# A change to a kernel

A Trainium2 kernel in Tile. Each change is traced through the code before it is run; then its result is given, and at the end why.

## The inputs

From the reference program:

~~~python
D_MODEL = 1024
BATCH = 1
SEQ = 4096
DEPTH = 1
DEC_BATCH = 8
DEC_SEQ = 4
PAST_LEN = 16384
PAGE_SIZE = 128
N_GROUPS = 4
GROUP_W = D_MODEL // N_GROUPS
MIX_W = N_GROUPS * GROUP_W
N_IN_BLOCKS = 12
IN_W = N_IN_BLOCKS * GROUP_W
SSM_CH = 16
SSM_GROUPS = GROUP_W // SSM_CH
SSM_STATE = 64
CONV_K = 3
HEAD_DIM = 64
SB_HEADS = GROUP_W // HEAD_DIM
SB_BIAS_INIT = -6.0
MEM_HEADS = 4
MEM_HEAD_DIM = GROUP_W // MEM_HEADS
N_MEM = 256
Q_BLOCK = 128
EPS = 1e-6
DT_MIN = 1e-3
DT_MAX = 1e-1
kernel_name = "hymba_s5_conv_stickbreak_mem_step"
~~~

The reference program's inputs, by name, type and shape:

~~~text
x_prompt: float32 [1, 4096, 1024]
x_sample: float32 [8, 4, 1024]
cache_sb_k: float32 [1280, 1, 128, 4, 64]
cache_sb_v: float32 [1280, 1, 128, 4, 64]
state_ssm_re: float32 [8, 1, 16, 64]
state_ssm_im: float32 [8, 1, 16, 64]
state_conv: float32 [8, 1, 2, 256]
cache_mem_k: float32 [8, 1, 256, 4, 64]
cache_mem_v: float32 [8, 1, 256, 4, 64]
page_table: int32 [8, 128]
mem_prompt: float32 [1, 256, 1024]
norm_g: float32 [1, 1024]
w_in: float32 [1, 1024, 3072]
w_out: float32 [1, 1024, 1024]
group_norm_g: float32 [1, 4, 256]
ssm_lambda_re: float32 [1, 16, 64]
ssm_lambda_im: float32 [1, 16, 64]
ssm_b_re: float32 [1, 16, 64, 16]
ssm_b_im: float32 [1, 16, 64, 16]
ssm_c_re: float32 [1, 16, 16, 64]
ssm_c_im: float32 [1, 16, 16, 64]
ssm_log_dt: float32 [1, 16]
ssm_d: float32 [1, 256]
ssm_w_glu: float32 [1, 256, 256]
conv_w: float32 [1, 3, 256]
sb_bias: float32 [1, 4]
w_mem_kv: float32 [1, 1024, 512]
final_norm_g: float32 [1024]
~~~

## The kernel

This version passes the check below. Parts that the changes do not touch are left out, as marked.

~~~python
import math
from contextlib import ExitStack
import concourse.bass as bass
import concourse.tile as tile
from concourse import mybir
from concourse._compat import with_exitstack
# ... lines 7 to 12 stand in the diff
PSUM = bass.MemoryType.PSUM
DRAM = bass.MemoryType.DRAM
SEQ, DM, GW = 4096, 1024, 256
KT = DM // 128
CH = 512
NCH = SEQ // CH
EPS = 1e-6
A_U, A_G, B_B, B_C, B_X, B_G, C_Q, C_K, C_V, C_G, M_Q, M_G = range(12)
def dap(ap, off, dims):
    return bass.AP(tensor=ap.tensor, offset=ap.offset + off, ap=dims)
@with_exitstack
def hymba_kernel(ctx: ExitStack, tc: tile.TileContext, x_p, x_s, cache_k, cache_v, s_re, s_im, s_conv,
# ... lines 25 to 31 left out
    mm, tr = nc.tensor.matmul, nc.tensor.transpose
    V, S, P, SP = nc.vector, nc.scalar, nc.gpsimd, nc.sync
    def act(out, in_, f=AF.Copy, **kw):
        return S.activation(out, in_, f, **kw)
    def tt(eng, out, a, b, op):
        return eng.tensor_tensor(out=out, in0=a, in1=b, op=op)
    cst = ctx.enter_context(tc.tile_pool(name="cst", bufs=1))
    dram = ctx.enter_context(tc.tile_pool(name="dram", bufs=1, space=DRAM))
    qscr = dram.tile([2, GW, SEQ], F32, name="qscr")
    kscr = dram.tile([2, GW, SEQ], F32, name="kscr")
    vscr = dram.tile([8, 2, 128, 4, 128], F32, name="vscr")
    gscr = dram.tile([GW, SEQ], F32, name="gscr")
    ascr = dram.tile([GW, SEQ], F32, name="ascr")
    mscr = [dram.tile([4, 128, 8, 128], F32, name=f"mscr{i}") for i in range(8)]
    hscr = dram.tile([32, 12 * GW], F32, name="hscr")
    yscr = dram.tile([8, 4, GW], F32, name="yscr")
    cscr = dram.tile([8, 6, GW], F32, name="cscr")
    PW = 5 * 128 + 2 * 129
    pack_d = dram.tile([128, 16, PW], F32, name="pack_d")
    ident = cst.tile([128, 128], F32, name="ident")
# ... lines 52 to 58 left out
    b4 = cst.tile([128, 4], F32, name="b4")
    nb4 = cst.tile([128, 4], F32, name="nb4")
# ... lines 61 to 64 left out
    def small_loads():
        SP.dma_start(b4, dap(sb_bias, 0, [[0, 128], [1, 4]]))
# ... lines 67 to 69 left out
    def biases():
        V.tensor_scalar(nb4, b4, -1.0, None, op0=ALU.mult)
        for h in range(4):
            V.tensor_copy(bdc[32 * h:32 * h + 32, 0:1], b4[32 * h:32 * h + 32, h:h + 1])
        V.tensor_scalar(bdc[:, 1:2], bdc[:, 0:1], -1.0, None, op0=ALU.mult)
    ycs = cst.tile([32, GW], F32, name="ycs")
    carry = cst.tile([128, 16], F32, name="carry")
    V.memset(carry, 0.0)
    bg = []
    def finish(g):
        for _ in g:
            pass
        if g in bg:
            bg.remove(g)
    def run_bg(skip=None):
        for g in list(bg):
            if g is not skip and next(g, "end") == "end":
                bg.remove(g)
    p1 = ExitStack()
    sb = p1.enter_context(tc.tile_pool(name="sb1", bufs=1))
    sx = ctx.enter_context(tc.tile_pool(name="sx", bufs=1, side="right"))
    ps = p1.enter_context(tc.tile_pool(name="ps1", bufs=1, space=PSUM))
    def ev(dt=F32, name="ev"):
        return sb.tile([128, 512], dt, tag="ev", name=name, bufs=5)
    def m4(name, shape=(128, 2, 512)):
        return sb.tile(list(shape), F32, tag="m4", name=name, bufs=5)
    def m8(name, shape=(128, 2, 1024)):
        return sb.tile(list(shape), F32, tag="m8", name=name, bufs=1)
    def trp(name="trp"):
        return ps.tile([128, 4, 128], F32, tag="tr", name=name, bufs=2)
    def msp(name="msp"):
        return ps.tile([128, 512], F32, tag="ms", name=name, bufs=2)
    ngr = sb.tile([128, DM], F32, name="ngr")
    wgl = cst.tile([128, 2, GW], F32, name="wgl")
    def consts():
        jp = ev(I32)[:, 0:128]
        P.iota(jp, pattern=[[1, 128]], base=0, channel_multiplier=-1)
        V.tensor_scalar(ident, jp, 0.0, None, op0=ALU.is_equal)
        t1 = ev()[:, 0:128]
        V.tensor_scalar(jmat, jp, 64.0, None, op0=ALU.is_equal)
# ... lines 110 to 115 left out
        tt(V, sel, ident[:, 0:33:32], ident[:, 64:97:32], ALU.add)
    def masks():
        pi = ev(I32)[:, 0:2]
        P.iota(pi[:, 0:1], pattern=[[0, 1]], base=0, channel_multiplier=1)
        pf = ev()[:, 0:5]
        pi, pj = pi[:, 0:1], pi[:, 1:2]
        V.tensor_scalar(pj, pi, 15, 2, op0=ALU.bitwise_and, op1=ALU.logical_shift_right)
        V.tensor_copy(pf[:, 0:1], pj)
        V.tensor_scalar(pj, pi, 5, None, op0=ALU.logical_shift_right)
        V.tensor_copy(pf[:, 1:2], pj)
        V.tensor_scalar(pj, pi, 3, None, op0=ALU.bitwise_and)
        V.tensor_copy(pf[:, 2:3], pj)
        V.tensor_scalar(pj, pi, 16, None, op0=ALU.bitwise_and)
# ... lines 129 to 136 left out
    def x_stats(x, n=128, then=lambda f: f()):
        ss = sb.tile([128, 4], F32, tag="ss", name="ss", bufs=4)
        for k in range(2):
            act(ev()[0:n], x[0:n, k * 512:(k + 1) * 512], AF.Square, accum_out=ss[0:n, k:k + 1])
        tt(V, ss[0:n, 0:1], ss[0:n, 0:1], ss[0:n, 1:2], ALU.add)
        V.tensor_scalar(ss[0:n, 0:1], ss[0:n, 0:1], 1.0 / DM, EPS, op0=ALU.mult, op1=ALU.add)
        tt(P, ss[0:n, 2:3], ss[0:n, 0:1], nhalf[0:n, 0:1], ALU.pow)
        then(lambda: V.scalar_tensor_tensor(x[0:n], x[0:n], ss[0:n, 2:3], ngr[0:n], op0=ALU.mult, op1=ALU.mult))
    xq = {}
    def x_tile(name="xt", dt=F32):
        return sx.tile([128, DM], dt, tag="xt", name=name, bufs=4)
# ... lines 148 to 150 left out
    def x_split(i, k4):
# ... lines 152 to 154 left out
        for k in range(4):
            tr(t[:, k, :], xs[:, (k4 * 4 + k) * 128:(k4 * 4 + k + 1) * 128], ident)
        hi = xh[:, k4 * 4:k4 * 4 + 4, 0, t0:t0 + 128]
        act(hi, t)
        tt(V, xh[:, k4 * 4:k4 * 4 + 4, 1, t0:t0 + 128], t, hi.bitcast(F32), ALU.subtract)
    def w_load(col):
        stg = sb.tile([128, KT, 128], F32, tag="stg", name="stg", bufs=2)
        SP.dma_start(stg, w_in[col // 128])
        return stg
    def w_split(stg, eng):
        whl = sb.tile([128, 2, KT, 128], F32R, tag="whl", name="whl", bufs=2)
        act(whl[:, 0], stg)
        lows.append(lambda: tt(eng, whl[:, 1], stg, whl[:, 0].bitcast(F32), ALU.subtract))
        return whl[:, 0], whl[:, 1]
    def proj(w, xh, o, t0, t1, between):
        hi, lo = w
        n = 4 if t1 - t0 > 256 else 2
        b = 4 - n
        for k in range(KT):
            mm(o[:, t0:t1], hi[:, k, :], xh[:, k, 0, t0:t1], start=(k == 0), stop=False)
            mm(o[:, t0:t1], hi[:, k, :], xh[:, k, 1, t0:t1], start=False, stop=False)
            mm(o[:, t0:t1], lo[:, k, :], xh[:, k, 0, t0:t1], start=False, stop=(k == KT - 1))
            if (k + 1) % (KT // n) == 0 and k + 1 < KT:
# ... lines 178 to 181 left out
    xsT = smpt[:, 0:256].rearrange("p (k n) -> p k n", k=KT)
    def sample_load():
        xt = x_tile()
        SP.dma_start(xt[0:32, :], x_s.rearrange("s t d -> (s t) d"))
        return xt
    def sample_x(xt):
        ti = ev(I32)[:, 0:128]
        P.iota(ti, pattern=[[0, 4], [1, 32]], base=128, channel_multiplier=-1)
        V.tensor_scalar(ti, ti, 31, None, op0=ALU.bitwise_and)
        V.tensor_scalar(rsum, ti, 0.0, None, op0=ALU.is_equal)
        x_stats(xt, 32)
    def sample_turn(xt):
        t = trp("xT")
        for k in range(KT):
            tr(t[:, k // 4, k % 4 * 32:k % 4 * 32 + 32], xt[0:32, k * 128:(k + 1) * 128], ident[0:32, 0:32])
        V.tensor_copy(smpt[:, 0:256], t[:, 0:2, :].rearrange("p a b -> p (a b)"))
    def sample_proj(stg, blk, ft):
        o = msp("sp")
        for k in range(KT):
# ... lines 201 to 204 left out
        soon.append(lambda: soon.append(lambda: soon.append(lambda: sample_sum(part, blk, ft))))
    def sample_sum(part, blk, ft):
        o = msp("ss")
        mm(o[:, 0:128], rsum, part, start=True, stop=True)
        if C_Q <= blk <= C_V:
            hq_done.append(blk)
            dst = hq[:, blk - C_Q, ft * 128:(ft + 1) * 128]
        else:
            dst = sb.tile([128, 128], F32, tag=f"r{ft + 1}", name="dst", bufs=1)
        act(dst, o[:, 0:128])
        if blk == C_Q:
            soon.append(lambda: dec_ready(ft))
        soon.append(lambda: SP.dma_start(hscr[:, blk * GW + ft * 128: blk * GW + ft * 128 + 128], dst[0:32]))
    def silu(o, then):
        sg = ev()
        act(sg, o, AF.Sigmoid)
# ... lines 221 to 224 left out
        soon.append(rest)
# ... lines 226 to 230 left out
    def merge_gen(Y, b, c, sqs):
        so = msp("so")
# ... lines 233 to 255 left out
    def split_store(o, dst, ft, tok):
        hi = ev(F32R)
        act(hi, o)
        soon.append(lambda: split_rest(o, hi, dst, ft, tok))
    def split_rest(o, hi, dst, ft, tok):
        lo = ev(F32R)
# ... lines 262 to 264 left out
    def natural_gen(f, ft, tok, dsts):
# ... lines 266 to 271 left out
        for d in dsts:
            dst = vscr[tok // 512, ft] if d is None else \
# ... lines 274 to 279 left out
        return sb.tile(list(shape), F32, name=name)
# ... lines 281 to 297 left out
        V.tensor_scalar(out, out, 1.0, None, op0=ALU.add)
        ki = kis_
        V.tensor_scalar(k, k, 127.0, None, op0=ALU.add)
        V.tensor_copy(ki, k)
        V.tensor_scalar(ki, ki, 23, None, op0=ALU.logical_shift_left)
# ... lines 303 to 316 left out
    def ssm_setup():
# ... lines 318 to 320 left out
        def T(name, n=1):
            used[0] += n
            return pad[:, used[0] - n:used[0], :].rearrange("p a b -> p (a b)")
# ... lines 324 to 358 left out
        sn, sh, cs = T("sn"), T("sh"), T("cs")
        act(sn, r, AF.Sin)
        act(sh, r, AF.Sin, scale=0.5)
# ... lines 362 to 383 left out
        V.tensor_scalar(fhi, f8, 16384.0, None, op0=ALU.mult)
# ... lines 385 to 390 left out
        bri, bir, b1, b2, bu, x1, x2 = (big[:, q, :].rearrange("p (g c) -> p g c", g=16) for q in range(7))
        for dst, top, bot in ((bri, b_re, b_im), (bir, b_im, b_re)):
# ... lines 393 to 480 left out
        return sb.tile([128, PW], F32, tag="pkt", name=name, bufs=3)
    def rotations():
        it = ev()[:, 0:129]
        P.iota(it, pattern=[[1, 129]], base=0, channel_multiplier=0, allow_small_or_imprecise_dtypes=True)
# ... lines 485 to 505 left out
    def ssm_gen(ufs, sc):
# ... lines 507 to 523 left out
        for ft in range(2):
# ... lines 525 to 537 left out
            for k in range(9):
                if pend is not None:
                    pk_, ub_, pp, kk = pend
# ... lines 541 to 561 left out
                xt = trp("xx")
# ... lines 563 to 565 left out
                cs, sn = pkt[:, 640:769], pkt[:, 769:898]
# ... lines 567 to 591 left out
        hp = msp("hp")
# ... lines 593 to 663 left out
        for hp in range(2):
            for i in range(2):
                tr(t[:, 2 * hp + i, :], mk[:, 0, i, hp * 128:(hp + 1) * 128], ident)
        for hp in range(2):
# ... lines 668 to 670 left out
    def mem_gen(mq, Y, hp):
        pts, mxs = [], []
        def scale(t):
# ... lines 674 to 684 left out
        def score(t):
# ... lines 686 to 688 left out
            mx = sb.tile([128, 8], F32, tag="mx", name="mx", bufs=4)
# ... lines 690 to 692 left out
            for h in range(2):
                act(p[:, h, :], s2[:, h * 256:(h + 1) * 256], AF.Exp, scale=0.125, bias=mx[:, 2 + h:3 + h],
                    accum_out=mx[:, 4 + h:5 + h])
# ... lines 696 to 748 left out
    U_G = 2
    NU = 32 // U_G
# ... lines 751 to 760 left out
        P.iota(io, pattern=[[0, 1]], base=0, channel_multiplier=1)
        V.tensor_scalar(io, io, 31, None, op0=ALU.bitwise_and)
# ... lines 763 to 772 left out
        P.indirect_dma_start(out=kq[j], out_offset=None, in_=ck_rows,
                             in_offset=bass.IndirectOffsetOnAxis(ap=idxk[:, u // NU, gg:gg + 1], axis=0))
# ... lines 775 to 799 left out
        P.iota(ti, pattern=[[0, 32], [1, 4]], base=128, channel_multiplier=-1)
        V.tensor_scalar(ti, ti, 3, None, op0=ALU.bitwise_and)
        V.tensor_scalar(lq, ti, 0.0, None, op0=ALU.is_equal)
        for o_ in oms:
# ... lines 804 to 807 left out
        P.iota(ti, pattern=[[0, 4], [1, 32]], base=0, channel_multiplier=-1)
        perm_o = ev()[0:16, 0:128]
        V.tensor_scalar(perm_o, ti, 0.0, None, op0=ALU.is_equal)
        P.iota(ti, pattern=[[4, 4], [100, 2], [0, 4], [1, 4]], base=0, channel_multiplier=-1)
        V.tensor_scalar(pt2, ti, 0.0, None, op0=ALU.is_equal)
# ... lines 813 to 820 left out
    def dec_q(ft):
        qt = sb.tile([128, 128], F32, tag="qT", name="qt", bufs=1)
# ... lines 823 to 826 left out
    def dec_new():
        big = m4("new", (128, 1024))[0:32]
        used = [0]
        def T(name, w):
            used[0] += w
            return big[:, used[0] - w:used[0]]
        qT, kT = T("qT", 256), T("kT", 256)
# ... lines 834 to 842 left out
        bt, om, tx, mk, wt = T("bt", 128), T("om", 128), T("tx", 132), T("mk", 32), qT[:, 0:128]
# ... lines 844 to 849 left out
        P.affine_select(out=mk, in_=mk, pattern=[[-1, 32]], compare_op=ALU.is_gt, fill=0.0, base=0,
                        channel_multiplier=1)
        m3 = mk.rearrange("p (s t) -> p s t", s=8)
        P.affine_select(out=m3, in_=m3, pattern=[[4, 8], [0, 4]], compare_op=ALU.is_gt, fill=0.0, base=4,
                        channel_multiplier=-1)
# ... lines 855 to 877 left out
        P.affine_select(out=sm, in_=sm, pattern=[[-4, 8]], compare_op=ALU.is_ge, fill=0.0, base=0,
                        channel_multiplier=1)
        P.affine_select(out=sm, in_=sm, pattern=[[4, 8]], compare_op=ALU.is_gt, fill=0.0, base=4,
                        channel_multiplier=-1)
# ... lines 882 to 891 left out
    def dec_end(s, to, tend):
        ob = osb
# ... lines 894 to 898 left out
        V.tensor_scalar(t4, hmask, tend, None, op0=ALU.mult)
# ... lines 900 to 913 left out
    def decode():
        nu = 8 * NU
        n = U_G * nu
        W = U_G * 128
# ... lines 918 to 924 left out
                kts[j] = sb.tile([128, 1024], F32, tag="kT", name="kT", bufs=2)
# ... lines 926 to 934 left out
        to = wt = wT = None
        Ts = {}
        for j in range(n + 6):
# ... lines 938 to 940 left out
            if g == 0 and 1 <= u <= nu:
                c = u - 1
                om = oms[c % 2]
                T = Ts[c] = sb.tile([128, W + 1], F32, tag="dT", name="dT", bufs=3)
                V.tensor_tensor_scan(T[:, ::-1], om[:, ::-1], om[:, ::-1],
                                     1.0 if c % NU == 0 else Ts[c - 1][:, 0:1], op0=ALU.mult, op1=ALU.bypass)
                wt = sb.tile([128, W], F32, tag="dw", name="dw", bufs=2)
# ... lines 948 to 956 left out
            if g == 0 and 2 <= u <= nu + 1:
                c = u - 2
                s, w = divmod(c, NU)
                if w == 0:
                    to = ps.tile([128, GW], F32, tag="dO", name="dO", bufs=1)
# ... lines 962 to 968 left out
            if g == 1 and 1 <= u <= nu:
                for k in range(U_G):
                    tr(t[:, k, :], wt[:, k * 128:(k + 1) * 128], ident)
                wT = sb.tile([128, 4, U_G, 16], F32, tag="dwT", name="dwT", bufs=2)
# ... lines 973 to 976 left out
            if g == 1 and j < n:
                om = oms[u % 2]
                bt = sb.tile([128, W], F32, tag="dbt", name="dbt", bufs=1)
                act(om[:, 0:W].rearrange("p (g i x) -> p g x i", g=U_G, x=4), zv, AF.Sigmoid, scale=-0.125,
                    bias=bdc[:, 1:2])
                act(bt.rearrange("p (g i x) -> p g x i", g=U_G, x=4), zv, AF.Sigmoid, scale=0.125, bias=bdc[:, 0:1])
    qst_t, kst_t, vt_t = {}, {}, {}
# ... lines 984 to 986 left out
        qst_t[qc, hp] = t
    def load_keys(qc, hp, kb, t):
        SP.dma_start(t.bitcast(F32), kscr[:, hp * 128:(hp + 1) * 128, kb * 512:(kb + 1) * 512].rearrange("l p n -> p l n"))
        kst_t[qc, hp, kb] = t
    xh = sb.tile([128, KT, 2, 512], F32R, name="xh")
    dec = dict(gen=None, acc=0.0)
    def dec_step(k):
        dec["acc"] += k
        while dec["gen"] is not None and dec["acc"] >= 1.0:
            dec["acc"] -= 1.0
            if next(dec["gen"], "end") == "end":
                dec["gen"] = None
    RATE = 1.42
    sl_ = dict(k=0, now=[])
    fast = []
    def slot():
# ... lines 1003 to 1007 left out
        if k == 1:
            sl_["now"] = list(bg)
        for n, g in enumerate(sl_["now"]):
            if (n % 2 == k // 2 or g in fast) and g in bg and next(g, "end") == "end":
                bg.remove(g)
# ... lines 1013 to 1017 left out
    seq = [(c,) + x for c in range(NCH) for x in (order1 if 0 < c < NCH - 1 else order7 if c else order0)]
    stgs, whls, pjs, ufs = {}, {}, {}, {}
    st = {}
    def w_fetch(i):
        if i < len(seq):
            _, blk, ft = seq[i]
            stgs[i] = w_load(blk * GW + ft * 128)
# ... lines 1025 to 1027 left out
    def w_sample(i):
        stg = stgs.pop(i)
# ... lines 1030 to 1032 left out
    def x_job():
        if jobs:
            x_split(*jobs.pop(0))
    def catch_up():
        for _ in range(len(soon)):
            soon.pop(0)()
    def between(b):
        catch_up()
        if lows and b >= 1:
            lows.pop(0)()
        slot()
        x_job()
    def part(i, t0, t1):
        if i not in pjs:
            pjs[i] = ps.tile([128, 512], F32, tag="pj", name="pj", bufs=2)
        proj(whls[i], xh, pjs[i], t0, t1, between)
    hq_done = []
    def dec_ready(ft):
        dec_q(ft)
        if ft:
            dec["gen"] = decode()
    def post(i):
        c, blk, ft = seq[i]
        o = pjs.pop(i)
# ... lines 1057 to 1060 left out
        elif blk in (C_K, C_V):
# ... lines 1062 to 1065 left out
            bg.append(natural_gen(f, ft, tok, [o_k2] if blk == C_K else [o_v2, None]))
        elif blk == A_U:
# ... lines 1068 to 1070 left out
            if c % 2 and ft:
# ... lines 1072 to 1075 left out
                st["ssm"] = ssm_gen(dict(ufs), c // 2)
                bg.append(st["ssm"])
                if c == NCH - 1:
                    fast.append(st["ssm"])
        elif blk == M_Q:
            mq = sb.tile([128, 512], F32, tag="mq", name="mq", bufs=2)
            act(mq, o)
            if ft == 0:
# ... lines 1084 to 1088 left out
                bg.append(chain(st["mem"]))
            st["mem"].append(mem_gen(mq, st["Ym"], ft))
        elif blk == B_C:
            conv_c(o, ft, c)
        elif blk == B_X:
            conv_x(o, ft, c)
        elif blk == B_B:
# ... lines 1096 to 1098 left out
        elif blk in (B_G, M_G):
# ... lines 1100 to 1105 left out
            def gated(sl, sq=st["sq"]):
                sq[ft] = gate(Y[:, ft, :], sl, b, ft)
                if ft:
                    bg.append(merge_gen(Y, b, c, sq))
# ... lines 1110 to 1115 left out
    SP.dma_start(ngr, dap(norm_g, 0, [[0, 128], [1, DM]]))
# ... lines 1117 to 1124 left out
    lows.pop(0)()
# ... lines 1126 to 1138 left out
    bg.append(dec_consts())
# ... lines 1140 to 1144 left out
    def new_keys():
        while len(hq_done) < 6:
# ... lines 1147 to 1150 left out
    while i < len(seq):
        c, k = divmod(i, npc)
        if k in (0, npc - 2):
            for z in range(2):
                for j in range(2):
# ... lines 1156 to 1160 left out
                    if i == z == 0 and j == 1:
                        sample_turn(xst)
                        dec_index()
                        fast.append(first())
                        bg.extend(fast + [new_keys()])
# ... lines 1166 to 1172 left out
                    new = [4 * c + 2, 4 * c + 3] if (k, z, j) == (0, 0, 0) else \
                        [4 * c + 4, 4 * c + 5] if (k, z, j) == (npc - 2, 1, 0) and c + 1 < NCH else []
# ... lines 1175 to 1184 left out
        else:
# ... lines 1186 to 1188 left out
            if 14 <= k < 18 and c + 1 < NCH:
                x_load(4 * c - 10 + k)
            if 17 <= k < 21 and c + 1 < NCH:
                x_stats(xq[4 * c - 13 + k], then=soon.append)
            if c == NCH - 1 and k == 18:
                load_q(0, 0)
                load_keys(0, 0, 0, x_tile("k0", F32R).rearrange("p (l n) -> p l n", l=2))
            part(i, 0, 512)
            post(i)
            slot()
            i += 1
    catch_up()
    catch_up()
    while bg or dec["gen"] is not None:
        run_bg()
        dec_step(1.0)
# ... lines 1205 to 1234 stand in the diff
    def wout_gen():
        for k in range(KT):
            stg = sb.tile([128, DM], F32, tag="x2", name="stg2", bufs=2)
            SP.dma_start(stg, w_out[0, k * 128:(k + 1) * 128, :])
# ... lines 1239 to 1311 stand in the diff
            act(sq, ya[0], AF.Square)
            sqs2.append(sq)
            if hp == 1:
                bg.append(merge_c(qc, y, list(sqs2)))
                sqs2.clear()
    sqs2 = []
    done_c = set()
    def merge_c(qc, y, sq):
        so = mtf("so")
        for ft in range(2):
            for hf in range(2):
                r = 64 * ft + 32 * hf
                mm(so[r:r + 32, 0:256], ones32, sq[ft][:, hf * 256:hf * 256 + 256], start=True, stop=True)
        ssb = ev2()[:, 0:256]
        act(ssb, so[:, 0:256])
        for ft in range(2):
            sl = ev2()
            SP.dma_start(sl, gscr[ft * 128:(ft + 1) * 128, qc * 512:(qc + 1) * 512])
            V.scalar_tensor_tensor(y[:, ft, :], y[:, ft, :], gnc[:, 4 + ft:5 + ft], sl, op0=ALU.mult, op1=ALU.mult)
        yield
        tp = mtf("rt")
# ... lines 1333 to 1336 left out
        V.tensor_scalar(rr, tp[:, 0:4], 1.0 / GW, EPS, op0=ALU.mult, op1=ALU.add)
        tt(P, rr, rr, nhalf[:, 0:4], ALU.pow)
        yield
        yield
        bc = mtf("bc")
        for t in range(4):
            tr(bc[:, t * 128:(t + 1) * 128], rr[:, t:t + 1].to_broadcast([128, 128]), ident)
        for ft in range(2):
            tt(V, y[:, ft, :], y[:, ft, :], bc, ALU.mult)
            SP.dma_start(mscr[qc][:, :, 4 + ft, :].rearrange("t p n -> p t n"),
                         y[:, ft, :].rearrange("p (t n) -> p t n", t=4))
# ... lines 1348 to 1354 stand in the diff
            for k in range(KT):
# ... lines 1356 to 1377 stand in the diff
        xt = sb.tile([128, DM], F32, tag="x2", name="xt2", bufs=2)
        SP.dma_start(xt, x_p[0, t * 128:(t + 1) * 128, :])
        yield
        mt = sb.tile([128, KT, 2, 128], F32R, tag="mt", name="mt", bufs=2)
        act(mt[:, :, 0, :], mr)
# ... lines 1383 to 1394 stand in the diff
    def out_step(n):
        ost["acc"] += n
        while ost["acc"] >= 1.0:
            if ost["gen"] is None:
                if ost["nxt"] is None:
                    out_ready()
                    ost["acc"] = min(ost["acc"], 1.0)
                    return ost["nxt"] is not None
                ost["gen"], ost["nxt"] = ost["nxt"], None
                if not ost["split"]:
                    next(ost["gen"])
                ost["split"] = False
# ... lines 1407 to 1413 stand in the diff
                ost["gen"] = None
        return True
    def sample_gen():
        def T(shape=(32, GW), name="g1"):
            return sb.tile(list(shape), F32, tag="g1", name=name, bufs=8)
        def T2K(shape, name="g2"):
            return sb.tile(list(shape), F32, tag="g2", name=name, bufs=3)
        def hload(blk):
            t = T()
            SP.dma_start(t, hscr[:, blk * GW:(blk + 1) * GW])
            return t
        msT = sb.tile([128, KT, 32], F32, tag="msT", name="msT", bufs=1)
        def merge(y, b, gblk):
            g, q, gn = hload(gblk), T(), T()
            SP.dma_start(gn, dap(gng, b * GW, [[0, 32], [1, 256]]))
            r = sb.tile([32, 2], F32, tag="smr", name="smr", bufs=2)
            yield
            act(q, y, AF.Square, accum_out=r[:, 0:1])
            V.tensor_scalar(r[:, 0:1], r[:, 0:1], 1.0 / GW, EPS, op0=ALU.mult, op1=ALU.add)
            tt(P, r[:, 1:2], r[:, 0:1], nhalf[0:32, 0:1], ALU.pow)
            act(q, g, AF.Sigmoid)
# ... lines 1435 to 1439 left out
            t = mtp()
            for k in range(2):
                tr(t[:, k, 0:32], y[:, k * 128:(k + 1) * 128], ident[0:32, 0:32])
            V.tensor_copy(msT[:, 2 * b:2 * b + 2, :], t[:, 0:2, 0:32])
# ... lines 1444 to 1454 left out
        for j in range(3):
            sh, cw = T(), T()
            SP.dma_start(cw, dap(conv_w, j * GW, [[0, 32], [1, 256]]))
# ... lines 1458 to 1471 left out
        t = mtp()
        tr(t[:, 0, :], h0r.rearrange("p a b -> p (a b)"), ident)
# ... lines 1474 to 1476 left out
        for q in range(8):
            for z in range(2):
# ... lines 1479 to 1485 left out
                t = mtp()
                for g in range(2):
                    tr(t[:, g, 0:8], us[:, g].rearrange("s j c -> s (j c)"), ident[0:8, 0:8])
# ... lines 1489 to 1493 left out
        for q in range(8):
# ... lines 1495 to 1498 left out
            t = mtp()
            for k in range(2):
# ... lines 1501 to 1506 left out
                mm(o, ident, hl[:, 0, g, :], start=False, stop=False)
# ... lines 1508 to 1515 left out
        t = mtp()
        tr(t[:, 0, :], hn.rearrange("p s g -> p (s g)"), ident)
# ... lines 1518 to 1525 left out
        V.tensor_scalar(a, a, 0.044715, 1.0, op0=ALU.mult, op1=ALU.add)
        tt(V, a, a, y, ALU.mult)
        act(a, a, AF.Sigmoid, scale=2.0 * math.sqrt(2.0 / math.pi))
        tt(V, y, y, a, ALU.mult)
        yield
        t = mtp()
        for k in range(2):
            tr(t[:, k, 0:32], y[:, k * 128:(k + 1) * 128], ident[0:32, 0:32])
# ... lines 1534 to 1536 left out
        o = mtf("glu")
        for k in range(2):
            mm(o[0:32, 0:GW], yT[:, k, :], wgl[:, k, :], start=(k == 0), stop=(k == 1))
        act(a, o[0:32, 0:GW], AF.Sigmoid)
        yield
        tt(V, y, y, a, ALU.mult)
        yield from merge(y, 0, A_G)
        q = hload(M_Q)
        yield
        t = mtp()
        for k in range(2):
            tr(t[:, k, 0:32], q[:, k * 128:(k + 1) * 128], ident[0:32, 0:32])
        qT = T((128, 2, 32))
        V.tensor_copy(qT, t[:, 0:2, 0:32])
# ... lines 1551 to 1557 stand in the diff
            m_ = mqs[s % 2]
            for h in range(4):
                r = slice(h % 2 * 64, h % 2 * 64 + 64)
                if s >= 2:
                    V.memset(m_[r, h, 4 * s - 8:4 * s - 4], 0.0)
                V.tensor_copy(m_[r, h, 4 * s:4 * s + 4], qT[r, h // 2, 4 * s:4 * s + 4])
            yield
            t = mtp()
            for hp in range(2):
                for i in range(2):
                    tr(t[:, 2 * hp + i, :], km[:, i, hp * 128:(hp + 1) * 128], ident)
# ... lines 1569 to 1582 stand in the diff
        t = mtp()
        for i in range(2):
            tr(t[:, i, :], p[:, i * 128:(i + 1) * 128], ident)
        pT = T((128, 8, 2, 16))
        for i in range(2):
            V.tensor_copy(pT[:, :, i, :].rearrange("p s (h q) -> p h s q", h=4),
                          t[:, i, :].rearrange("p (h s q) -> p h s q", h=4, s=8))
        e2 = T((128, 48))
        V.memset(e2, 0.0)
        for k in range(4):
            V.tensor_scalar(e2[:, 16 + 4 * k:20 + 4 * k], e_big[:, 28:32], pmask[:, k:k + 1], None, op0=ALU.mult)
        yield
        obs = []
        vms = {}
        def vload(s):
            if s < 8:
                vms[s] = T2K((128, 2, GW))
                SP.dma_start(vms[s], cmem_v[s, 0].rearrange("(i p) h d -> p i (h d)", p=128))
        vload(0)
# ... lines 1602 to 1618 stand in the diff
            obs.append(ob)
        yield
        o = mtf("ym")
        for z in range(2):
            mm(o[0:32, 0:GW], e2[:, 16 - 16 * z:48 - 16 * z], obs[z], start=(z == 0), stop=(z == 1))
        y = T()
        V.tensor_copy(y, o[0:32, 0:GW])
        yield from merge(y, 3, M_G)
        ost["sample"] = msT
    def out_sample(msT):
        xt = sb.tile([128, DM], F32, tag="x2", name="xt_s", bufs=2)
        SP.dma_start(xt[0:32], x_s.rearrange("s t d -> (s t) d"))
        yield
        mt = sb.tile([128, KT, 2, 128], F32R, tag="mt", name="mt_s", bufs=2)
        V.memset(mt.bitcast(F32), 0.0)
        act(mt[:, :, 0, 0:32], msT)
# ... lines 1635 to 1677 stand in the diff
        'cache_mem_k', 'cache_mem_v', 'page_table', 'mem_prompt', 'norm_g', 'w_in', 'w_out', 'group_norm_g',
        'ssm_lambda_re', 'ssm_lambda_im', 'ssm_b_re', 'ssm_b_im', 'ssm_c_re', 'ssm_c_im', 'ssm_log_dt', 'ssm_d',
        'ssm_w_glu', 'conv_w', 'sb_bias', 'w_mem_kv', 'final_norm_g']
_OUTS = [(1, 4096, 1024), (8, 4, 1024), (1, 1, 4096, 4, 64), (1, 1, 4096, 4, 64), (1, 1, 16, 64), (1, 1, 16, 64),
         (1, 1, 2, 256), (1, 1, 256, 4, 64), (1, 1, 256, 4, 64), (8, 1, 4, 4, 64), (8, 1, 4, 4, 64),
         (8, 1, 16, 64), (8, 1, 16, 64), (8, 1, 2, 256)]
def _lay(name, a):
    if name in ('w_in', 'w_mem_kv'):
        return a.reshape(KT, 128, -1, 128).transpose(2, 1, 0, 3)
    return a
def kernel(**inputs):
# ... lines 1689 to 1695 left out
    for name in _INS:
        a = _np.ascontiguousarray(_lay(name, inputs[name]))
        arrays[f"in_{name}_dram"] = a
        args.append(nc.dram_tensor(f"in_{name}_dram", a.shape, _mybir.dt.from_np(a.dtype), kind="ExternalInput").ap())
    for i, shape in enumerate(_OUTS):
        args.append(nc.dram_tensor(f"out_{i}_dram", shape, _mybir.dt.float32, kind="ExternalOutput").ap())
# ... lines 1702 to 1705 left out
~~~

## The check

Each version is built for the chip and then run in the instruction-level simulator with its race detector on. The run must end, and the outputs must be finite and agree with the reference within bounds. A version can fail by a data race, a semaphore race, a deadlock, NaN or inf, wrong values, a read of memory that it has not written, or a refusal by the build. The simulator fills memory that was never written with NaN and refuses most reads of bytes that still belong to an earlier tile. Tile gives a tile its slot at its first write; tiles of one tag take their slots in the order in which the code first writes them, while other ready work may be reordered; a deadlock over slots is found when the kernel is built. The race detector takes semaphore waits and drains, with what follows from them, as order. Queue order serves between TensorE's matmuls and transposes, except in the row-tile case below; on another engine it does not order a compute instruction's write after an earlier compute instruction's read, whatever the distance. It also counts as data races, when nothing orders them, two engines on one PSUM bank and 32-partition quadrant, reads included; two matmuls from different row tiles of one tiling mode into one bank and quadrant; and two Pool instructions in which different Q7 cores both read or both write the same 16 partitions, the cores being counted from each operand's start partition. A wait on an engine's compute instruction covers its earlier compute instructions. Most reads of SBUF or PSUM bytes last written under another tensor's name are refused, padding included.

## Change 1, to the kernel above

~~~diff
--- before.py
+++ after.py
@@ -7,6 +7,7 @@
 F32 = mybir.dt.float32
 F32R = mybir.dt.float32r
 I32 = mybir.dt.int32
+BF16 = mybir.dt.bfloat16
 AF = mybir.ActivationFunctionType
 ALU = mybir.AluOpType
 AX = mybir.AxisListType
@@ -1205,30 +1206,29 @@
     p1.close()
     sb = ctx.enter_context(tc.tile_pool(name="sb2", bufs=1, reuse_waits="tile"))
     ps = ctx.enter_context(tc.tile_pool(name="ps2", bufs=1, space=PSUM, reuse_waits="tile"))
-    for tag, n, w in (("mt", 2, 2048), ("fg", 1, 1024), ("msT", 1, 256), ("yb", 2, 1024), ("x2", 2, 1024),
+    for tag, n, w in (("mt", 2, 2048), ("fg", 1, 1024), ("msT", 1, 256), ("x2", 2, 1024),
                       ("ev2", 4, 512), ("g1", 8, 256), ("rr2", 2, 32)):
         sb.tile([128, w], F32, tag=tag, name=tag, bufs=n)
     def ev2(dt=F32, name="ev2"):
         return sb.tile([128, 512], dt, tag="ev2", name=name, bufs=4)
     def wop(name="wo"):
         if ost.get("tail"):
-            return ps.tile([128, 512], F32, tag="z", name=name, bufs=3)
+            return ztile(name)[:, 0, :]
         return ps.tile([128, 512], F32, tag="wo", name=name, bufs=1)
     def wtp(name="wt"):
-        return ps.tile([128, 4, 128], F32, tag="wt", name=name, bufs=3)
-    def mtp(name="m2"):
-        return ps.tile([128, 4, 128], F32, tag="wt", name=name, bufs=3)
+        return ps.tile([128, 4, 128], F32, tag="wt", name=name, bufs=2)
+    mtp = wtp
+    def ztile(name="z"):
+        return ps.tile([128, 2, 512], F32, tag="z", name=name, bufs=2)
     def mtf(name):
         return mtp(name).rearrange("p a b -> p (a b)")
     blocks = [(qc, hp, kb) for qc in range(NCH) for hp in range(2) for kb in range(qc, -1, -1)]
     def load_v2(qc, hp, kb, eng=SP):
-        v = sb.tile([128, 4, 128], F32, tag="vt2", name="vt2", bufs=3)
+        v = sb.tile([128, 4, 128], F32, tag="vt2", name="vt2", bufs=2)
         eng.dma_start(v, vscr[kb, hp])
         vt_t[qc, hp, kb] = v
     def load_kv(*b):
-        load_keys(*b, sb.tile([128, 2, 512], F32R, tag="kst", name="kst", bufs=3))
-        load_v2(*b)
-    load_v2(*blocks[0], P)
+        load_keys(*b, sb.tile([128, 2, 512], F32R, tag="kst", name="kst", bufs=2))
     wo = sb.tile([128, KT, 2, DM], F32R, name="wo")
     fg = sb.tile([128, DM], F32, tag="fg", name="fg", bufs=1)
     SP.dma_start(fg, dap(fin_g, 0, [[0, 128], [1, DM]]))
@@ -1239,73 +1239,97 @@
             act(wo[:, k, 0, :], stg)
             tt(V, wo[:, k, 1, :], stg, wo[:, k, 0, :].bitcast(F32), ALU.subtract)
             yield
-    om2 = [sb.tile([128, 513], F32, name=f"om2_{i}") for i in range(2)]
+    idr = sb.tile([128, 128], F32R, name="idr")
+    maskr = sb.tile([128, 128], F32R, name="maskr")
+    V.tensor_copy(idr, ident)
+    mkf = ev2()[:, 0:128]
+    V.memset(mkf, 0.0)
+    P.affine_select(out=mkf, in_=mkf, pattern=[[-1, 128]], compare_op=ALU.is_gt, fill=-1e30, base=0,
+                    channel_multiplier=1)
+    V.tensor_copy(maskr, mkf)
+    om2 = [sb.tile([128, 2, 513], F32, name=f"om2_{i}") for i in range(2)]
     for o_ in om2:
-        V.memset(o_[:, 512:513], 1.0)
+        V.memset(o_[:, :, 512:513], 1.0)
     cy = sb.tile([128, 8], F32, name="cy")
     ya = {}
     Yc = {}
-    def stage_a(i, qc, hp, kb, qt):
-        ks = kst_t[qc, hp, kb]
-        diag = kb == qc
-        n = (qt + 1) * 128 if diag else 512
-        ws = []
-        qs = qst_t[qc, hp]
-        zs = [ps.tile([128, 512], F32, tag="z", name="z", bufs=3) for h in range(2)]
-        for lq_, lk in ((0, 0), (0, 1), (1, 0)):
-            for h in range(2):
-                r = slice(64 * h, 64 * h + 64)
-                mm(zs[h][:, 0:n], qs[r, lq_, qt * 128:(qt + 1) * 128], ks[r, lk, 0:n],
-                   start=(lq_ + lk == 0), stop=(lq_ == 1))
-        for h in range(2):
-            z, hd = zs[h], 2 * hp + h
-            om = om2[h]
-            T = sb.tile([128, 513], F32, tag="T2", name="T2", bufs=2)
-            c = cy[:, 2 * qt + h:2 * qt + h + 1]
-            bt = sb.tile([128, 512], F32, tag="bt2", name="bt2", bufs=4)
-            act(om[:, 0:n], z[:, 0:n], AF.Sigmoid, scale=-0.125, bias=nb4[:, hd:hd + 1])
-            act(bt[:, 0:n], z[:, 0:n], AF.Sigmoid, scale=0.125, bias=b4[:, hd:hd + 1])
+    def blocks_of(qc, kb, qp):
+        return (2 * qp + 1, 2 * qp + 2) if kb == qc else (4, 4)
+    def scores(qc, hp, kb, qp):
+        qs, ks, diag = qst_t[qc, hp], kst_t[qc, hp, kb], kb == qc
+        nb = blocks_of(qc, kb, qp)
+        zs = [ztile() for h in range(2)]
+        for j in range(2):
+            n, q0 = 128 * nb[j], (2 * qp + j) * 128
+            for lq_, lk in ((0, 0), (0, 1), (1, 0)):
+                for h in range(2):
+                    r = slice(64 * h, 64 * h + 64)
+                    mm(zs[h][:, j, 0:n], qs[r, lq_, q0:q0 + 128], ks[r, lk, 0:n],
+                       start=(lq_ + lk == 0), stop=(lq_ == 1 and not diag))
+        if diag:
+            for j in range(2):
+                for h in range(2):
+                    mm(zs[h][:, j, 128 * nb[j] - 128:128 * nb[j]], idr, maskr, start=False, stop=True)
+        return zs
+    def stage_a(z, qc, hp, kb, qp, h):
+        diag, hd, om = kb == qc, 2 * hp + h, om2[h]
+        nb = blocks_of(qc, kb, qp)
+        T = sb.tile([128, 2, 513], F32, tag="T2", name="T2", bufs=2)
+        bt = sb.tile([128, 2, 512], F32, tag="bt2", name="bt2", bufs=4)
+        c = 4 * h + 2 * qp
+        for sign, to, b in ((-0.125, om, nb4), (0.125, bt, b4)):
             if diag:
-                P.affine_select(out=om[:, n - 128:n], in_=om[:, n - 128:n], pattern=[[-1, 128]],
-                                compare_op=ALU.is_gt, fill=1.0, base=0, channel_multiplier=1)
-                P.affine_select(out=bt[:, n - 128:n], in_=bt[:, n - 128:n], pattern=[[-1, 128]],
-                                compare_op=ALU.is_gt, fill=0.0, base=0, channel_multiplier=1)
-                if n < 512:
-                    V.memset(om[:, n:n + 1], 1.0)
-            o = om[:, 0:n + 1]
-            V.tensor_tensor_scan(T[:, 0:n + 1][:, ::-1], o[:, ::-1], o[:, ::-1],
-                                 1.0 if diag else c, op0=ALU.mult, op1=ALU.bypass)
-            if kb:
-                P.tensor_copy(c, T[:, 0:1])
-            tt(P if (2 * i + h) % 8 in (1, 5) else V, bt[:, 0:n], bt[:, 0:n], T[:, 1:n + 1], ALU.mult)
-            ws.append(bt)
-        return ws, n
-    wts, cnt = {}, [0]
-    def stage_b(qt, ws, n):
-        for h in range(2):
+                for j in range(2):
+                    n = 128 * nb[j]
+                    act(to[:, j, 0:n], z[:, j, 0:n], AF.Sigmoid, scale=sign, bias=b[:, hd:hd + 1])
+            else:
+                act(to[:, :, 0:512], z, AF.Sigmoid, scale=sign, bias=b[:, hd:hd + 1])
+        for j in range(2):
+            n = 128 * nb[j]
+            if n < 512:
+                V.memset(om[:, j, n:n + 1], 1.0)
+            o = om[:, j, 0:n + 1]
+            V.tensor_tensor_scan(T[:, j, 0:n + 1][:, ::-1], o[:, ::-1], o[:, ::-1],
+                                 1.0 if diag else cy[:, c + j:c + j + 1], op0=ALU.mult, op1=ALU.bypass)
+        if kb:
+            P.tensor_copy(cy[:, c:c + 2], T[:, :, 0])
+        if diag:
+            for j in range(2):
+                n = 128 * nb[j]
+                tt(P if j else V, bt[:, j, 0:n], bt[:, j, 0:n], T[:, j, 1:n + 1], ALU.mult)
+        else:
+            tt(P, bt, bt, T[:, :, 1:513], ALU.mult)
+        return bt
+    def stage_b(w, qc, hp, kb, qp, h):
+        nb = blocks_of(qc, kb, qp)
+        wT = sb.tile([128, 4, 2, 128], F32, tag="wT2", name="wT2", bufs=3)
+        for p in range((nb[1] + 1) // 2):
             t = wtp()
-            cnt[0] += 1
-            for k in range(n // 128):
-                tr(t[:, k, :], ws[h][:, k * 128:(k + 1) * 128], ident)
-            if qt % 2 == 0:
-                wts[h] = sb.tile([128, 4, 2, 128], F32, tag="wT2", name="wT2", bufs=4)
-            (act if h or cnt[0] % 8 == 1 else V.tensor_copy)(wts[h][:, 0:n // 128, qt % 2, :], t[:, 0:n // 128, :])
-        return dict(wts)
-    def stage_c(qc, hp, kb, qt, wTs):
-        if kb == qc and qt == 1:
+            done = []
+            for kk in range(2):
+                for j in range(2):
+                    if 2 * p + kk < nb[j]:
+                        k = 2 * p + kk
+                        tr(t[:, 2 * kk + j, :], w[:, j, k * 128:(k + 1) * 128], ident)
+                        done.append(2 * kk + j)
+            to = wT[:, 2 * p:2 * p + 2].rearrange("p k j n -> p (k j) n")
+            f = V.tensor_copy if h == 0 and p == 0 else act
+            for lo, hi in ([(0, 4)] if len(done) == 4 else [(0, 2), (3, 4)]):
+                f(to[:, lo:hi, :], t[:, lo:hi, :])
+        return wT
+    def stage_c(wTs, qc, hp, kb, qp):
+        if kb == qc and qp == 0:
             ya[0] = ps.tile([128, 512], F32, tag="ya", name="ya", bufs=1)
         v = vt_t[qc, hp, kb]
-        last = qt % 2 == 0
-        q1 = qt - 1 if last else qt
-        nk = q1 + 1 if kb == qc else 4
-        for k in range(2, nk) if last else range(min(nk, 2)):
-            q0 = q1 if kb == qc and k == nk - 1 else q1 - 1
+        nb = blocks_of(qc, kb, qp)
+        for k in range(nb[1]):
+            j0 = int(k >= nb[0])
             for h in range(2):
-                mm(ya[0][h * 64:h * 64 + 64, q0 * 128:(q1 + 1) * 128], v[:, k, h * 64:h * 64 + 64],
-                   wTs[h][:, k, q0 - q1 + 1:2, :].rearrange("p a b -> p (a b)"),
-                   start=(kb == qc and qt == 1 and k == 0), stop=(kb == 0 and k == nk - 1),
+                mm(ya[0][h * 64:h * 64 + 64, (2 * qp + j0) * 128:(2 * qp + 2) * 128], v[:, k, h * 64:h * 64 + 64],
+                   wTs[h][:, k, j0:2, :].rearrange("p a b -> p (a b)"),
+                   start=(kb == qc and qp == 0 and k == 0), stop=(kb == 0 and k == nb[1] - 1),
                    skip_group_check=True)
-        if kb == 0 and qt == 4:
+        if kb == 0 and qp == 1:
             y = Yc.setdefault(qc, sb.tile([128, 2, 512], F32, tag="Yc", name="Yc", bufs=1) if hp == 0 else None)
             act(y[:, hp, :], ya[0])
             sq = sb.tile([128, 512], F32, tag="sq2", name="sq2", bufs=2)
@@ -1348,7 +1372,6 @@
         yield
         done_c.add(qc)
     def out_unit(mt, xt, rows, dst):
-        yb = sb.tile([128, DM], F32, tag="yb", name="yb", bufs=2)
         for half in range(2):
             o = wop()
             cs = slice(half * 512, half * 512 + 512)
@@ -1356,22 +1379,24 @@
                 mm(o, mt[:, k, 0, :], wo[:, k, 0, cs], start=(k == 0), stop=False)
                 mm(o, mt[:, k, 0, :], wo[:, k, 1, cs], start=False, stop=False)
                 mm(o, mt[:, k, 1, :], wo[:, k, 0, cs], start=False, stop=(k == KT - 1))
-                if k == KT // 2 - 1:
+                if k % 2 and k < KT - 1:
                     yield
-            tt(V, yb[0:rows, cs], o[0:rows], xt[0:rows, cs], ALU.add)
+            tt(V, xt[0:rows, cs], o[0:rows], xt[0:rows, cs], ALU.add)
             if half == 0:
                 yield
-        bg.append(out_norm(yb, xt, rows, dst))
-    def out_norm(yb, xt, rows, dst):
+        bg.append(out_norm(xt, rows, dst))
+    def out_norm(xt, rows, dst):
         yield
         ss = sb.tile([128, 2], F32, tag="ss2", name="ss2", bufs=3)
-        act(xt[0:rows], yb[0:rows], AF.Square, accum_out=ss[0:rows, 0:1])
+        junk = sb.tile([128, DM], BF16, tag="ev2", name="junk", bufs=4)
+        act(junk[0:rows], xt[0:rows], AF.Square, accum_out=ss[0:rows, 0:1])
         V.tensor_scalar(ss[0:rows, 0:1], ss[0:rows, 0:1], 1.0 / DM, EPS, op0=ALU.mult, op1=ALU.add)
         tt(P, ss[0:rows, 1:2], ss[0:rows, 0:1], nhalf[0:rows, 0:1], ALU.pow)
         yield
-        V.scalar_tensor_tensor(yb[0:rows], yb[0:rows], ss[0:rows, 1:2], fg[0:rows], op0=ALU.mult, op1=ALU.mult)
-        yield
-        SP.dma_start(dst, yb[0:rows])
+        V.scalar_tensor_tensor(xt[0:rows], xt[0:rows], ss[0:rows, 1:2], fg[0:rows], op0=ALU.mult, op1=ALU.mult)
+        yield
+        SP.dma_start(dst, xt[0:rows])
+        ost["open"] -= 1
     def out_tile(t):
         mr = sb.tile([128, KT, 128], F32, tag="mr", name="mr", bufs=1)
         SP.dma_start(mr, mscr[t // 4][t % 4])
@@ -1383,12 +1408,16 @@
         tt(V, mt[:, :, 1, :], mr, mt[:, :, 0, :].bitcast(F32), ALU.subtract)
         yield
         yield from out_unit(mt, xt, 128, o_yp[0, t * 128:(t + 1) * 128, :])
-    ost = dict(t=0, gen=None, nxt=None, acc=0.0, done=0, split=False)
+    ost = dict(open=0, t=0, gen=None, nxt=None, acc=0.0, done=0, split=False)
     def out_ready():
+        if ost["open"] == 2:
+            return
         if ost["nxt"] is None and ost.get("sample") is not None:
+            ost["open"] += 1
             ost["nxt"] = out_sample(ost.pop("sample"))
             next(ost["nxt"])
         if ost["nxt"] is None and ost["t"] < 4 * NCH and ost["t"] // 4 in done_c:
+            ost["open"] += 1
             ost["nxt"] = out_tile(ost["t"])
             next(ost["nxt"])
             ost["t"] += 1
@@ -1407,7 +1436,7 @@
                 out_ready()
             ost["acc"] -= 1.0
             ost["done"] += 1
-            if ost["done"] % 4 == 3 and ost["nxt"] is not None and not ost["split"]:
+            if ost["done"] % 8 == 6 and ost["nxt"] is not None and not ost["split"]:
                 next(ost["nxt"])
                 ost["split"] = True
             if next(ost["gen"], "end") == "end":
@@ -1551,7 +1580,7 @@
         mqs = [T((128, 4, 32)) for _ in range(2)]
         for m_ in mqs:
             V.memset(m_, 0.0)
-        so = ps.tile([128, 512], F32, tag="z", name="sms", bufs=3)
+        p = T((128, GW))
         for s in range(8):
             km = T2K((128, 2, GW))
             SP.dma_start(km, cmem_k[s, 0].rearrange("(i p) h d -> p i (h d)", p=128))
@@ -1569,14 +1598,18 @@
             kT = T2K((128, 2, GW))
             V.tensor_copy(kT.rearrange("p a (i m) -> p (a i) m", i=2), t)
             yield
+            so = mtf("sms")
             for h in range(4):
-                mm(so[32 * h:32 * h + 32, 0:GW], m_[:, h, :], kT[:, h // 2, :], start=(s == 0), stop=(s == 7),
-                   skip_group_check=True)
-        p = T((128, GW))
+                mm(so[32 * h:32 * h + 32, 0:GW], m_[:, h, :], kT[:, h // 2, :], start=True, stop=True)
+            if s:
+                tt(V, p, so[:, 0:GW], p, ALU.add)
+            else:
+                V.tensor_copy(p, so[:, 0:GW])
+        yield
         mx = sb.tile([128, 4], F32, name="smx")
-        V.tensor_reduce(mx[:, 0:1], so[:, 0:GW], axis=AX.X, op=ALU.max)
+        V.tensor_reduce(mx[:, 0:1], p, axis=AX.X, op=ALU.max)
         V.tensor_scalar(mx[:, 1:2], mx[:, 0:1], -0.125, None, op0=ALU.mult)
-        act(p, so[:, 0:GW], AF.Exp, scale=0.125, bias=mx[:, 1:2], accum_out=mx[:, 2:3])
+        act(p, p, AF.Exp, scale=0.125, bias=mx[:, 1:2], accum_out=mx[:, 2:3])
         V.reciprocal(mx[:, 3:4], mx[:, 2:3])
         V.tensor_scalar(p, p, mx[:, 3:4], None, op0=ALU.mult)
         yield
@@ -1602,17 +1635,16 @@
         vload(1)
         for z in range(2):
             yield
-            o = ps.tile([128, 512], F32, tag="z", name="smv", bufs=3)
+            ob = T((128, GW))
+            V.memset(ob, 0.0)
             for k in range(4):
                 s = 4 * z + k
                 vm = vms.pop(s)
                 vload(s + 2)
                 yield
+                o = mtf("smv")
                 for i in range(2):
                     mm(o[32 * k:32 * k + 16, 0:GW], pT[:, s, i, :], vm[:, i, :], start=(i == 0), stop=(i == 1))
-            ob = T((128, GW))
-            V.memset(ob, 0.0)
-            for k in range(4):
                 r = slice(32 * k, 32 * k + 16)
                 tt(V, ob[r].rearrange("p (h d) -> p h d", h=4), o[r, 0:GW].rearrange("p (h d) -> p h d", h=4),
                    hmask[r, :, None].to_broadcast([16, 4, 64]), ALU.mult)
@@ -1635,43 +1667,44 @@
         tt(V, mt[:, :, 1, 0:32], msT, mt[:, :, 0, 0:32].bitcast(F32), ALU.subtract)
         yield
         yield from out_unit(mt, xt, 32, o_ys.rearrange("s t d -> (s t) d"))
-    units = [(qc, hp, kb, qt) for (qc, hp, kb) in blocks for qt in range(4)]
+    units = [(qc, hp, kb, qp) for (qc, hp, kb) in blocks for qp in range(2)]
     nu = len(units)
     smp = sample_gen()
     bg.append(smp)
-    sa, sbq = {}, {}
-    LAG = 2
-    for i in range(nu + LAG + 2):
-        j = i - LAG
-        if 0 <= j < nu:
-            ws, n = sa.pop(j)
-            sbq[j] = stage_b(units[j][3], ws, n)
+    ws, wTs = {}, {}
+    def outs(i, parts):
         if i < nu:
-            qc, hp, kb, qt = units[i]
-            if qt == 0:
-                bi = i // 4
+            out_step(max(0.0, 8.0 * (4 * NCH - 5) - ost["done"]) / (nu - i) / parts)
+    for i in range(nu + 2):
+        if i >= 2:
+            wTs[i - 2, 1] = stage_b(ws.pop((i - 2, 1)), *units[i - 2], 1)
+        if i < nu:
+            qc, hp, kb, qp = units[i]
+            zs = scores(*units[i])
+            if qp == 0:
+                bi = i // 2
+                load_v2(*blocks[bi], SP if i else P)
                 if bi + 1 < len(blocks):
                     load_kv(*blocks[bi + 1])
                     if blocks[bi + 1][:2] != (qc, hp):
                         load_q(*blocks[bi + 1][:2])
-            sa[i] = stage_a(i, qc, hp, kb, qt)
+            ws[i, 0] = stage_a(zs[0], *units[i], 0)
+        outs(i, 2)
+        if 1 <= i <= nu:
+            wTs[i - 1, 0] = stage_b(ws.pop((i - 1, 0)), *units[i - 1], 0)
         if i < nu:
-            out_step(max(0.0, 4.0 * (4 * NCH - 5) - ost["done"]) / (nu - i))
-        if i == 5:
+            ws[i, 1] = stage_a(zs[1], *units[i], 1)
+        if i >= 2:
+            stage_c([wTs.pop((i - 2, h)) for h in range(2)], *units[i - 2])
+        outs(i, 1)
+        if i == 2:
             bg.append(wout_gen())
-        run_bg(smp if i < 10 or i % 2 else None)
-        if j >= 1:
-            qc, hp, kb, qt = units[j - 1] if j - 1 < nu else units[-1]
-            if qt % 2 and j - 1 < nu:
-                stage_c(qc, hp, kb, qt, sbq[j - 1])
-            elif j >= 2:
-                qc, hp, kb, qt = units[j - 2]
-                stage_c(qc, hp, kb, qt + 1, sbq[j - 2])
+        run_bg(smp if i < 5 else None)
     ost["tail"] = True
     while bg:
         run_bg()
-        out_step(1.0)
-    while out_step(1.0) or bg:
+        out_step(2.0)
+    while out_step(2.0) or bg:
         run_bg()
     assert ost["t"] == 4 * NCH and ost["gen"] is None
 _INS = ['x_prompt', 'x_sample', 'cache_sb_k', 'cache_sb_v', 'state_ssm_re', 'state_ssm_im', 'state_conv',
~~~

### Trace

1. The hunks in order.
 - A BF16 alias is added.
 - Pools: tag `yb` is dropped; `z` becomes [128,2,512] with bufs 2, `wt` goes 3 to 2, `vt2` 3 to 2, `kst` 3 to 2. `load_kv` loads keys only.
 - New tiles `idr` and `maskr`; `om2`, `T2` and `bt2` double in width; `wT2` goes 4 to 3.
 - `scores`, `stage_a`, `stage_b` and `stage_c` now work on pairs of query tiles, and the mask comes from a matmul.
 - `out_unit` and `out_norm` work in place in `xt`, with a BF16 `junk` under tag `ev2` and the counter `ost["open"]`.
 - Sample scores accumulate in SBUF `p`; sample values use a `wt` tile per k.
 - The main loop has two units per block.

2. Space. PSUM: `z` 2x2 banks, `wo` 1, `wt` 2, `ya` 1, which is 8 of 8. SBUF deltas per partition: yb -8192, vt2 -2048, kst -4096, wT2 -4096, om2 about +4096, T2 about +4096, bt2 +8192, idr and maskr +1024. The sum is about -1024, so the total shrinks.

3. Mask. `affine_select` keeps 0 where p - x > 0 and otherwise fills -1e30, the same predicate as the removed selects. `mm(..., idr, maskr)` gives out[p,x] = maskr[p,x]; products with 0 stay finite. Sigmoid at scale -0.125 gives 1 and at 0.125 gives 0, matching the old fills 1.0 and 0.0. Both operands are F32R written by `V.tensor_copy`, before any score.

4. Accumulation bits. Bank j of zs[h] gets `start` with its first matmul over 0:n, so the bits of 0:n are set. The mask matmul covers the last 128 columns with start=False and adds there. For qp=0, j=1 the stop covers only 128:256 of 0:256. The Trainium skill says the stop flag has no effect on the chip. Whether the group check objects to the narrower stop is not visible here.

5. Row tiles. Do two row tiles meet in one bank? The 64-row matmuls of h=0 and h=1 go to different zs, hence different banks. The mask matmul uses all 128 rows, overlapping both row tiles and belonging to another tiling mode, so the same-mode rule does not name it. The skill states that matmuls start and complete in program order. For zs[1] a tile at row 64 is followed by a full one; this is a residual risk.

6. Slots of z. Unit i writes zs[0] and zs[1]; `stage_a(zs[0])` and `stage_a(zs[1])` both come before `scores` of i+1. Two slots suffice. In the tail `ztile(name)[:, 0, :]` is one bank, written before it is read.

7. Stage a, diagonal. qp=0: nb=(1,2); qp=1: nb=(3,4). Act writes 0:n, the memset writes column n where n<512, and the scan reads 0:n+1. With n=512 column 512 holds the preset 1.0, which nothing overwrites. `T[:, :, 0]` is written for both j. `cy` index 4h+2qp+j covers 0..7, and every non-diagonal read follows the diagonal's copy because that copy ran with kb>0. Closed by `if kb:`.

8. Stage b. nb=(1,2): p=0 transposes slots 0, 1, 3 and copies (0,2),(3,4). nb=(3,4): p=0 is full, p=1 gives slots 0, 1, 3. Full blocks: four slots twice. Slot 2, never written in the short case, is never read. `stage_c` reads `j0:2` with j0=1 exactly where k>=nb[0], which skips the same hole.

9. ya. `start` comes only at diagonal qp=0, k=0, for h=0 and h=1 in disjoint quadrants. Columns 128:256 were written at k=0, so k=1 adds; columns 256:512 meet clear bits at qp=1 and are overwritten first. The values come out right.

10. Rotation. bt2: (i,0) reuses (i-2,0), consumed in iteration i-1; (i,1) reuses (i-2,1), consumed at the top of i. wT2: (i-2,0), (i-2,1), (i-1,0) are live until `stage_c(i-2)`; (i-1,1) is written in i+1. vt2: block b is loaded at 2b, its slot last read at iteration 2b-1. kst: block b+1 is loaded after `scores(2b)`, its slot last read at 2b-1. The last trips i=nu and nu+1 pop only existing keys.

11. Yc has one slot. The merge for qc=0 is appended at iteration 5 and steps at 5, 6, 7, 8; the next Yc write comes in `stage_c` at 9. The printed yields put the last reads of y (the multiply and DMA) in the fourth step, which is iteration 8. Lines 1333 to 1336 are left out and could hold one more yield.

12. Output. `out_unit` has 3 yields plus 1 in the first half, 3 and the end in the second: 8 steps, matching 8.0 and `% 8 == 6`. x2 and mt have two slots; `if ost["open"] == 2` holds a third tile back until an output DMA is written in code. mr has one slot: the conversion to mt is emitted when nxt becomes gen at the latest, before another opens. `wout_gen` writes wo k=0..7 at iterations 2..9, while done_c gains 0 no earlier than 9 and the first out_step after that is in 10. Does the tail stop early at open 2? `or bg` keeps the loop alive while out_norm is pending.

13. Junk: 1024 BF16 is 2048 bytes, equal to the ev2 slot; nothing reads it, and accum_out stays FP32 in `ss`.

14. Sample scores. Each s writes four disjoint quadrants with start=True, all of 0:GW. `m_` is nonzero only in columns 4s..4s+3, since s-2's are cleared, so adding into p equals the former accumulation. s=0 writes p by copy before any add. Each add has one PSUM input. g1 live then: qT, two mqs, p, within 8.

15. Sample values: ob is memset first, then each k reads o[r, 0:GW], just written by its two matmuls. Three g2 slots serve vm(s), s+1, s+2. The printed wt tiles are drained before the next yield, so two slots do; most of lines 1498 to 1515 is unseen, and a pair live there would still fit.

16. Weighing. No printed line yields a fault. The riskiest new access is the 128-row mask matmul onto banks just written by 64-row tiles; its other tiling mode and the separate bank per h close it for the checker. Next come the narrow stop and the exact Yc timing. The forecast is that the version passes.

Verdict before the run: it passes the check (chance of passing: 77 in 100).

### Result

The version passed the check.

## Why change 1 passed

A near version deadlocked:

~~~text
DeadlockException: Deadlock detected!
Tile xt2_25550 (needed by I-25551, InstDMACopy from kernel.py::1403) is waiting for a slot of tag 'x2' of pool 'sb2' (bufs=2); all of that tag's slots are held by xt2_25208, xt2_25240.
Tile wt_25681 (needed by I-25682, InstMatmult from kernel.py::1313) is waiting for a slot of tag 'wt' (without tag= or offset=, a tile's tag is its name) of pool 'ps2' (bufs=2); all of that tag's slots are held by rt_25672, wt_25625.
If the tiles on a line above must be live at the same time, raise bufs= for their tag or give some of them another tag.
  line 1730, in kernel: with _tile.TileContext(nc) as tc:
~~~

From that version to this one:

~~~diff
--- before.py
+++ after.py
@@ -1397,4 +1397,5 @@
         yield
         SP.dma_start(dst, xt[0:rows])
+        ost["open"] -= 1
     def out_tile(t):
         mr = sb.tile([128, KT, 128], F32, tag="mr", name="mr", bufs=1)
@@ -1408,10 +1409,14 @@
         yield
         yield from out_unit(mt, xt, 128, o_yp[0, t * 128:(t + 1) * 128, :])
-    ost = dict(t=0, gen=None, nxt=None, acc=0.0, done=0, split=False)
+    ost = dict(open=0, t=0, gen=None, nxt=None, acc=0.0, done=0, split=False)
     def out_ready():
+        if ost["open"] == 2:
+            return
         if ost["nxt"] is None and ost.get("sample") is not None:
+            ost["open"] += 1
             ost["nxt"] = out_sample(ost.pop("sample"))
             next(ost["nxt"])
         if ost["nxt"] is None and ost["t"] < 4 * NCH and ost["t"] // 4 in done_c:
+            ost["open"] += 1
             ost["nxt"] = out_tile(ost["t"])
             next(ost["nxt"])
~~~

The easiest place to break is tag `x2`, which has two slots. The change drops `yb` and adds in place: `tt(V, xt[0:rows, cs], o[0:rows], xt[0:rows, cs], ALU.add)`. A tile's `xt` therefore lives until `SP.dma_start(dst, xt[0:rows])`, written three yields into `out_norm`. Before the change, its last use was the ACT Square.

`out_step` calls `out_ready()` once `nxt` has become `gen`. Without a guard, one tile can be in `out_norm`, a second in `gen`, and a third issue its load on SP. That load needs the first tile's slot, while the first tile's output DMA comes later on the same SP queue.

The near version's message shows this: `xt2_25550`, needed by an InstDMACopy, waits while `xt2_25208` and `xt2_25240` hold both slots. The `wt_25681` line is likely a consequence, work stuck behind the stalled queue; the message does not trace that chain.

`if ost["open"] == 2: return`, the increments at opening, and `ost["open"] -= 1` after the output DMA keep a third load from being written before that DMA. The rule comes from the message and the check: slots are given at first write, in code order.

The trace in hindsight. The forecast was right. Step 12 decided it: it names the two `x2` slots, the guard and the tail's `or bg`. It does not say why the guard is needed, namely that the slot's release now sits behind the waiting load on SP. Step 16 ranked the mask matmul and the narrow stop as the main risks, with the `Yc` timing, and left the `x2` slot hazard out.

Recounts agree: SBUF -1008 bytes per partition before padding and -1024 with tiles padded to 32 bytes, PSUM 8 banks, 8 output steps, Yc last read at iteration 8 and rewritten at 9.

The result settles for the checker the narrow stop, the mask matmul and the `Yc` timing; it settles nothing about the chip. Step 11 rested on left-out lines; step 15 guessed about unseen `wt` tiles.

To carry over. When a change makes a buffer serve in place until its output DMA, count how many of its tiles the generators can open before that DMA is written. Check also whether the next load waits for the slot on the same queue ahead of it.
